# A change to a kernel

A Trainium2 kernel in raw Bass. Each change is traced through the code before it is run; then its result is given, and at the end why.

## The inputs

From the reference program:

~~~python
D_MODEL = 1024
BATCH = 1
SEQ = 512
DEPTH = 1
NORM_EPS = 1e-6
N_MOD = 6
RW_HEADS = 8
RW_HEAD_DIM = 64
RW_WIDTH = RW_HEADS * RW_HEAD_DIM
RW_DECAY_LORA = 64
RW_AAA_LORA = 64
RW_GATE_LORA = 128
RW_GN_EPS = 64e-5
RW_COLS = 3 * RW_WIDTH + RW_DECAY_LORA + RW_AAA_LORA + RW_GATE_LORA
NSA_HEADS = 8
NSA_KV_GROUPS = 2
NSA_HPG = NSA_HEADS // NSA_KV_GROUPS
NSA_HEAD_DIM = 64
NSA_WIDTH = NSA_HEADS * NSA_HEAD_DIM
NSA_KV_WIDTH = NSA_KV_GROUPS * NSA_HEAD_DIM
NSA_N_BRANCH = 3
NSA_COLS = NSA_WIDTH + 6 * NSA_KV_WIDTH + NSA_N_BRANCH * NSA_HEADS
CMP_LEN = 32
CMP_STRIDE = 16
CMP_RATIO = CMP_LEN // CMP_STRIDE
CMP_HIDDEN = 256
SEL_BLK = 64
SEL_RATIO = SEL_BLK // CMP_STRIDE
SEL_TOPN = 16
WINDOW = 512
Q_BLK = 128
ROPE_THETA = 10000.0
MASK_NEG = -1e30
SEL_FORCE = 1e9
N_BRANCHES = 2
MERGE_COLS = N_BRANCHES * D_MODEL
IN_COLS = RW_COLS + NSA_COLS + MERGE_COLS
N_EXPERT_GROUPS = 4
EXPERTS_PER_GROUP = 8
N_EXPERTS = N_EXPERT_GROUPS * EXPERTS_PER_GROUP
~~~

The reference program's inputs, by name, type and shape:

~~~text
x: float32 [1, 512, 1024]
c: float32 [1, 1024]
w_ada: float32 [1, 1024, 6144]
b_ada: float32 [1, 6144]
norm_mix_g: float32 [1, 1024]
w_in: float32 [1, 1024, 5144]
rwkv_mu: float32 [1, 1792]
rwkv_w0: float32 [1, 512]
rwkv_w2: float32 [1, 64, 512]
rwkv_a0: float32 [1, 512]
rwkv_a2: float32 [1, 64, 512]
rwkv_g2: float32 [1, 128, 512]
rwkv_kk: float32 [1, 512]
rwkv_ka: float32 [1, 512]
rwkv_rk: float32 [1, 8, 64]
rwkv_ln_w: float32 [1, 512]
rwkv_ln_b: float32 [1, 512]
cmp_pe_k: float32 [1, 32, 64]
cmp_w1_k: float32 [1, 2048, 256]
cmp_w2_k: float32 [1, 256, 64]
cmp_pe_v: float32 [1, 32, 64]
cmp_w1_v: float32 [1, 2048, 256]
cmp_w2_v: float32 [1, 256, 64]
p_rwkv: float32 [1, 512, 1024]
p_nsa: float32 [1, 512, 1024]
w_out: float32 [1, 1024, 1024]
norm_ffn_g: float32 [1, 1024]
w_router_grp: float32 [1, 1024, 4]
b_router_grp: float32 [1, 4]
w_router_exp: float32 [1, 1024, 32]
b_router_exp: float32 [1, 32]
moe_w_gate: float32 [1, 32, 1024, 512]
moe_w_up: float32 [1, 32, 1024, 512]
moe_w_down: float32 [1, 32, 512, 1024]
norm_final_g: float32 [1024]
~~~

## The kernel

This version passes the check below. Parts that the changes do not touch are left out, as marked.

~~~python
from contextlib import ExitStack
import numpy as np
import concourse.bass as bass
from concourse import mybir
P = 128
D = 1024
T = 512
NT = T // P
KD = D // P
RW = 512
HEADS = 8
HD = 64
CT = RW // P
RW_COLS = 3 * RW + 64 + 64 + 128
ZT_TILES = RW_COLS // P
# ... lines 16 to 24 left out
NPAIR = E // 2
# ... lines 26 to 29 left out
RP = 3
FRONT = 5
# ... lines 32 to 40 left out
def constants():
# ... lines 42 to 82 left out
    for k in sorted(parts, key=late):
# ... lines 84 to 86 left out
        cols.append(parts[k].astype(f))
    return np.concatenate(cols, 1), at, common
def stream_units(A):
    ada = A["w_ada"][0].rearrange("(p k) n -> p k n", k=KD)
    win = A["w_in"][0].rearrange("(p k) n -> p k n", k=KD)
    units = []
    def ada_unit(u):
# ... lines 94 to 102 stand in the diff
    ada_unit(5)
    win_unit("zr3", 1536, 256)
    ada_unit(6)
    win_unit("q", NSA0, 512)
# ... lines 107 to 111 left out
    for n in range(4):
        j, b = n // 2, n % 2
        win_unit(f"zg{b}{j}", GATE0 + D * b + 512 * j, 512)
        if n < 2:
            ada_unit(10 + n)
    for name in ("k", "v"):
        units.append((f"w1{name}", [(0, P, (16, 256), A[f"cmp_w1_{name}"][0].rearrange("(l q) f -> q l f", q=P))]))
    units.append(("p_rwkv", [(0, P, (4, D), A["p_rwkv"][0].rearrange("(j p) n -> p j n", j=4))]))
    p_nsa = A["p_nsa"][0].rearrange("(g j d) n -> g d j n", g=2, j=4)
    units.append(("p_nsa", [(HD * g, HD, (4, D), p_nsa[g]) for g in range(2)]))
    wo = A["w_out"][0].rearrange("(p k) n -> p k n", k=KD)
    for h in range(2):
        units.append((f"wo{h}", [(0, P, (4, D), wo[:, 4 * h:4 * h + 4, :])]))
    return units
def build(nc, A, out):
    consts_np, at, NC = constants()
# ... lines 128 to 134 stand in the diff
        arrived.append(total[where[n]])
        turn_of.append(fills[where[n]])
        fills[where[n]] += 1
    fills[R2 - 1] += 1
    fills[0] += 1
    with ExitStack() as top:
        stage_sems = []
        def sem(name):
            stage_sems.append(nc.alloc_semaphore(name))
            return stage_sems[-1]
# ... lines 145 to 148 left out
        def alloc(ctx, name, shape, dt=F32):
            return ctx.enter_context(nc.sbuf_tensor(name, shape, dt))
        def sb(name, shape, dt=F32):
            return alloc(top, name, shape, dt)
        ring = sb("ring", [P, RP, SLOT])
# ... lines 154 to 157 left out
        mod = sb("mod", [P, 6, D])
        mcol = sb("mcol", [P, 2, KD])
        ps = top.enter_context(nc.psum_tensor("ps", [P, 8, 512], F32))
        gates_dram = nc.dram_tensor("gates_dram", [2, T, D], F32).ap()
        mod_dram = nc.dram_tensor("mod_dram", [1, 2, D], F32).ap()
        u2_dram = nc.dram_tensor("u2_dram", [T, D], F32).ap()
        y_dram = nc.dram_tensor("y_dram", [2 * T, D], F32).ap()
        def C(name):
            a, b = at[name]
            return cst[:, a:b]
# ... lines 168 to 174 stand in the diff
            return ring_slot(where[index[name]])[:, 0:k * n].rearrange("p (k n) -> p k n", k=k)
        def need(eng, name):
            n = index[name]
            eng.wait_ge(unit_in[where[n]], arrived[n])
        def give_back(eng, name):
            eng.sem_inc(unit_free[where[index[name]]], 1)
        def load_units(eng, first, last):
            for n in range(first, last):
                if turn_of[n]:
# ... lines 184 to 190 stand in the diff
                        at_ += k * w
        def warm(pe, n=8):
            for _ in range(n):
                pe.matmul(ps[:, 7, :], C("ident"), cst[:, 0:T], start=True, stop=True)
# ... lines 195 to 224 left out
        stage1 = top.enter_context(ExitStack())
        crow = alloc(stage1, "crow", [P, KD])
        csil = alloc(stage1, "csil", [P, KD])
        csig = alloc(stage1, "csig", [P, KD])
        bada = alloc(stage1, "bada", [12, 512])
        bcol = alloc(stage1, "bcol", [P, 2, KD])
        gcol = alloc(stage1, "gcol", [P, KD])
        scol = alloc(stage1, "scol", [P, 2, KD])
        n1s = alloc(stage1, "n1s", [P, 4, NT])
        uT = alloc(stage1, "uT", [P, KD, T])
        acc = alloc(stage1, "acc", [P, 2, 512])
# ... lines 236 to 265 left out
        s_c, s_h, s_small = sem("s_c"), sem("s_h"), sem("s_small")
        s_csig, s_dve, s_bf, s_par, s_parT = sem("s_csig"), sem("s_dve"), sem("s_bf"), sem("s_par"), sem("s_parT")
        s_acc, s_modp, s_mod, s_zp, s_ze, s_zbz, s_shift = (sem(f"s_{x}") for x in
            "acc modp mod zp ze zbz shift".split())
        c_ld, c_pe, c_kc, c_blk, c_g1, c_th, c_h, c_kT, c_dve, c_v0 = (
            sem(f"c_{n}") for n in "ld pe kc blk g1 th h kT dve v0".split())
        c_fill = sem("c_fill")
        s_gd = [sem(f"s_gd{n}") for n in range(2)]
        (w_ld, w_th, w_kk, w_sq, w_ss, w_lp, w_e, w_rk, w_use, w_b, w_A, w_rn, w_pool, w_job,
         w_jobA, w_jobD) = (
            sem(f"w_{n}") for n in "ld th kk sq ss lp e rk use b A rn pool job jobA jobD".split())
# ... lines 277 to 282 stand in the diff
        ztiles += [("q", "q", i, 0) for i in range(NT)]
        ztiles += [("T", "kcvc", ZT_TILES + t, P * t) for t in range(2)]
        ztiles += [("kv", "kv", i, 0) for i in range(NT)]
        ztiles += [("gl", None, i, 0) for i in range(NT)]
        zg0 = len(ztiles)
        ztiles += [("zg", f"zg{b}{j}", i, 0) for j in range(2) for b in range(2) for i in range(NT)]
        last_of = {u: n for n, (_, u, _, _) in enumerate(ztiles) if u}
        ada_at, u, now = [], 4, 0
        for _, name, _, _ in ztiles:
            ada_at.append([])
            now = index[name] if name else now
            while u < 12 and index[f"ada{u}"] < now + RP - 1:
                ada_at[-1].append(u)
# ... lines 296 to 301 left out
        job_at = {(kind, c): k for k, (_, kind, c) in enumerate(jobs)}
        by_act = [sum(kind in "HVWAU" for _, kind, _ in jobs[:k + 1]) for k in range(len(jobs))]
        by_dve = [sum(kind in "SBPKC" for _, kind, _ in jobs[:k + 1]) for k in range(len(jobs))]
# ... lines 305 to 309 left out
                                    ((18, 20, 22, 28), (19, 21, 23, 29), (18, 20, 22, 28)))
        with nc.Block() as block:
            @block.sync
# ... lines 313 to 320 stand in the diff
                sp.wait_ge(s_ze, 20)
                for parity in range(2):
                    for g in range(2):
                        sp.dma_start(kc2[HD * parity:HD * parity + HD, :, g, 0:T - parity],
                                     kcvc[HD * g:HD * g + HD, :, parity:T]).then_inc(c_kc, 16)
                load_units(sp, index["w1k"], index["w1v"] + 1)
# ... lines 327 to 329 left out
            def _(pool):
                link = Chain(pool, w_pool)
                pool.dma_start(gcol[:, :], A["norm_mix_g"][0].rearrange("(p k) -> p k", k=KD)).then_inc(s_small, 16)
                pool.dma_start(bcol[:, :, :], A["b_ada"][0, 0:2 * D].rearrange("(s p k) -> p s k", s=2, k=KD))\
# ... lines 334 to 337 left out
                for name in ("rwkv_mu", "rwkv_w0", "rwkv_a0", "rwkv_kk", "rwkv_ka"):
                    v = A[name].rearrange("a (t p) -> (a t) p", p=P)
                    pool.dma_start(parr[row:row + v.shape[0], :], v).then_inc(s_par, 16)
# ... lines 341 to 346 stand in the diff
                pool.dma_start(lora[0:HD, :], A["rwkv_w2"][0]).then_inc(w_ld, 16)
                pool.dma_start(lora[HD:P, :], A["rwkv_a2"][0]).then_inc(w_ld, 16)
                for n, name in enumerate(("k", "v")):
# ... lines 350 to 374 left out
                for i in range(NT):
                    pool.wait_ge(s_ze, 21 + i)
                    for b in range(2):
                        k = kv[:, i, 256 * b:256 * b + 128].rearrange("p (h d) -> p h d", d=32)
                        kh = kv[:, i, 256 * b:256 * b + 128].rearrange("p (g c d) -> p g c d", c=2, d=32)
                        t, s_ = (rope_k[:, x_, :].rearrange("p (h d) -> p h d", d=32) for x_ in range(2))
                        th, sh = (rope_k[:, x_, :].rearrange("p (g c d) -> p g c d", c=2, d=32) for x_ in range(2))
# ... lines 382 to 386 left out
                        link(pool.tensor_tensor(kh[:, :, 1, :], th[:, :, 1, :], sh[:, :, 0, :], ALU.add))
# ... lines 388 to 390 left out
                for n in range(2):
                    for half in range(2):
                        for g in range(2):
                            src = kc2[:, n, g, :].rearrange("p (m r x) -> p r m x", r=8, x=2)
                            link(pool.tensor_tensor(blk[n][:, 8 * half:8 * half + 8, g, :],
                                                    src[:, :, half:half + NCMP, 0],
                                                    peT[:, n, 8 * half:8 * half + 8].unsqueeze(2)
                                                    .to_broadcast([P, 8, NCMP]), ALU.add))
                    pool.sem_inc(c_blk, 1)
                pool.wait_ge(c_ld, 96)
            @block.scalar
# ... lines 402 to 417 stand in the diff
                    act.wait_ge(x_T, n + 1)
                    act.activation(uT[:, 4 * b:4 * b + 4, P * i:P * i + P],
                                   ps[:, n % 4, :].rearrange("p (k t) -> p k t", k=4), ACT.Copy).then_inc(x_ev, 1)
                act.wait_ge(s_parT, 1)
                act.activation(par[:, :], ps[:, 6, 0:34], ACT.Copy).then_inc(s_mod, 1)
                nshift = 0
                for n, (kind, _, i, _) in enumerate(ztiles):
                    act.wait_ge(s_zp, n + 1)
                    src = ps[:, n % 4, :]
                    if kind == "T" and i < ZT_TILES:
# ... lines 428 to 431 left out
                        dst = zb[:, nshift % 2, 1:T + 1]
                        nshift += 1
                    elif kind == "T":
                        dst = kcvc[:, i - ZT_TILES, :]
                    elif kind == "gl":
                        dst, src = glog[:, i, :], ps[:, n % 4, 0:24]
                    elif kind == "zg":
                        m = n - zg0
                        if m >= 2:
                            act.wait_ge(s_gd[m % 2], 16 * (m // 2))
                        if m == 0:
                            act.wait_ge(w_job, job_at["P", 0] + 1)
# ... lines 444 to 450 stand in the diff
                        act.dma_start(gates_dram[b, P * i:P * i + P, 512 * j:512 * j + 512], gst[:, m % 2, :])\
                            .then_inc(s_gd[m % 2], 16)
                    if 5 <= n < 5 + CT:
# ... lines 454 to 458 left out
                    if n == zg0:
                        act.wait_ge(s_ze, zg0)
                        act.activation(gate[:, :, :], glog[:, :, :], ACT.Sigmoid).then_inc(c_th, 1)
# ... lines 462 to 464 left out
                    if n == 14:
                        act.wait_ge(s_shift, 14)
                        act.activation(zrT[:, 13, :], zrT[:, 13, :], ACT.Sigmoid).then_inc(w_th, 1)
                    for k, kind, c in jobs_after(n, "HVWA"):
                        act.wait_ge(w_job, k + 1)
                        if kind == "H":
                            act.activation(norms[:, :], side(k)[0:HEADS, :], ACT.Sqrt).then_inc(w_jobA, 1)
                        elif kind == "V":
                            act.activation(vt[:, :, P * c:P * c + P], side(k).rearrange("p (i d) -> p i d", i=NT),
                                           ACT.Copy).then_inc(w_jobA, 1)
# ... lines 475 to 479 left out
                        else:
                            if c:
                                act.wait_ge(w_b, c)
                            act.activation(av[:, :], side(k), ACT.Sigmoid, bias=par[:, 18 + c:19 + c]).then_inc(w_jobA, 1)
                    if n in exp_at:
# ... lines 485 to 490 left out
                        act.activation(ee[:, :], logp[:, :], ACT.Exp, scale=DK).then_inc(w_e, 1)
                        lp = chunks(logp[:, :])
                        act.activation(chunks(ei[:, :]), lp[:, :, 1:], ACT.Exp, scale=-DK).then_inc(w_e, 1)
                        act.activation(e0s[:, c % 2, :], lp[:, :, 0], ACT.Exp, scale=-DK).then_inc(w_e, 1)
                    for u in ada_later[n]:
                        act.wait_ge(s_modp, u + 1)
                        act.activation(mod[:, u // 2, 512 * (u % 2):512 * (u % 2) + 512], ps[:, 4 + u % 2, :],
                                       ACT.Copy).then_inc(s_mod, 1)
                for n in range(2):
                    act.wait_ge(c_g1, n + 1)
                    act.activation(h2, h1, ACT.Tanh, scale=float(np.sqrt(2 / np.pi))).then_inc(c_th, 1)
            @block.vector
            def _(dve):
                link = Chain(dve, s_dve)
                dve.wait_ge(s_csig, 1)
                link(dve.tensor_tensor(csil[:, :], crow[:, :], csig[:, :], ALU.mult))
                dve.sem_inc(s_csil, 1)
                def ada(u):
                    need(dve, f"ada{u}")
                    w = slot(f"ada{u}", KD, 512)
                    a = acc[:, u % 2, :]
                    if u >= 2:
                        dve.wait_ge(s_modp, u - 1)
                    link(dve.tensor_scalar(a, w[:, 0, :], csil[:, 0:1], None, ALU.mult))
                    for k in range(1, KD):
# ... lines 516 to 551 stand in the diff
                    dve.wait_ge(w_jobA, by_act[job_at["W", c]])
                    for i in range(NT):
                        link(dve.tensor_tensor_scan(wtab[:, P * i:P * i + P], C("ones"),
                                                    sg[:, c % 2, P * i:P * i + P], 0.0, ALU.mult, ALU.add))
# ... lines 556 to 561 left out
                    dve.sem_inc(w_lp, 1)
# ... lines 563 to 581 left out
                def compressed_hidden(k, c):
                    pp = side(k)[:, 0:4 * NCMP]
                    if c == 0:
                        dve.wait_ge(s_modp, 12)
# ... lines 586 to 589 left out
                    dve.sem_inc(w_jobD, 1)
# ... lines 591 to 612 left out
                for n in range(len(ztiles) + 1):
                    kind, name, i, _ = ztiles[n] if n < len(ztiles) else ("end", None, 0, 0)
                    if kind == "T" and i < ZT_TILES:
                        dve.wait_ge(s_ze, n + 1)
# ... lines 617 to 625 left out
                    if n == 10:
                        dve.wait_ge(w_jobA, by_act[job_at["H", 0]])
                        link(dve.tensor_scalar(norms[:, :], norms[:, :], 1e-12, None, ALU.max))
                        dve.reciprocal(norms[:, :], norms[:, :]).then_inc(w_rn, 1)
                    for k, what, c in jobs_after(n - 1, "SBPKC"):
                        dve.wait_ge(w_job, k + 1)
                        if what == "P":
# ... lines 633 to 635 left out
                            dve.sem_inc(c_pe, 1)
# ... lines 637 to 651 left out
                    if zg0 + 4 <= n < zg0 + 4 + NT:
                        m = n - zg0 - 4
                        dve.wait_ge(s_ze, 15 + m)
                        x_ = q[:, m, :].rearrange("p (h d) -> p h d", d=32)
                        xh = q[:, m, :].rearrange("p (g c d) -> p g c d", c=2, d=32)
                        t, s_ = (v.rearrange("p (h d) -> p h d", d=32) for v in (zd[:, 0:512], wtab[:, :]))
                        th, sh = (v.rearrange("p (g c d) -> p g c d", c=2, d=32) for v in (zd[:, 0:512], wtab[:, :]))
# ... lines 659 to 661 left out
                        link(dve.tensor_tensor(s_, x_, sin, ALU.mult))
                        link(dve.tensor_tensor(xh[:, :, 0, :], th[:, :, 0, :], sh[:, :, 1, :], ALU.subtract))
                        link(dve.tensor_tensor(xh[:, :, 1, :], th[:, :, 1, :], sh[:, :, 0, :], ALU.add))
            @block.tensor
            def _(pe):
                pe.wait_ge(s_const, 16)
                pe.wait_ge(s_c, 32)
                def spread_mod(u):
                    pe.wait_ge(s_acc, u + 1)
                    pe.wait_ge(s_mod, max(u, 5))
# ... lines 672 to 699 stand in the diff
                    for b in range(2):
                        n = 2 * i + b
                        if n >= 4:
                            pe.wait_ge(x_ev, n - 3)
                        for k in range(4):
                            ins = pe.transpose(ps[:, n % 4, P * k:P * k + P], xv[:, 4 * b + k, :], C("ident"))
                        ins.then_inc(x_T, 1)
                def side_job(k, kind, c):
# ... lines 708 to 744 left out
                    elif kind == "C":
# ... lines 746 to 750 left out
                                                start=(t == 0), stop=(t == 1))
                    else:
                        pe.wait_ge(w_rk, c + 1)
                        for i in range(NT):
# ... lines 755 to 780 stand in the diff
                for n, (kind, name, i, c0) in enumerate(ztiles):
                    if name and name != "zr0":
# ... lines 783 to 797 stand in the diff
                        else:
                            w = slot(name, KD, 512)[:, k, :]
                            if kind == "q":
                                w = w.rearrange("p (g j d) -> p j g d", g=2, j=4)
                            ins = pe.matmul(ps[:, n % 4, :], uT[:, k, P * i:P * i + P], w, start=(k == 0), stop=(k == KD - 1))
                    ins.then_inc(s_zp, 1)
                    if name and last_of[name] == n:
                        pe.wait_ge(s_zp, n + 1)
                        give_back(pe, name)
                    for u in ada_later[n]:
                        spread_mod(u)
                    if 6 <= n < 6 + CT:
# ... lines 810 to 816 left out
                        if c == CT - 1:
                            pe.wait_ge(w_ss, CT)
                            pe.sem_inc(w_job, 1)
# ... lines 820 to 839 left out
        (a_bf, a_qT, a_q, a_kT, a_k, a_sc, a_dve, a_cad, a_csub, a_cex, a_cp, a_cT, a_cTe, a_S, a_mx, a_ex, a_rc, a_scl, a_TR,
         a_evD, a_evA, a_PV, a_o, a_oe) = (
            sem(f"a_{n}") for n in ("bf qT q kT k sc dve cad csub cex cp cT cTe S mx ex rc scl TR "
                                    "evD evA PV o oe").split())
        a_col = sem("a_col")
        items = [(j, i, b) for j in range(CT) for i in (3, 0, 2, 1) for b in range(2)]
        NI = len(items)
        GI = NI // CT
# ... lines 848 to 850 left out
        with nc.Block() as block:
            @block.sync
            def _(sp):
# ... lines 854 to 859 left out
            def _(pool):
                for t in range(NI):
                    j, i, _ = items[t]
# ... lines 863 to 870 left out
            def _(dve):
# ... lines 872 to 884 left out
                def compressed(step):
                    for g in range(2):
                        if step == 0:
# ... lines 888 to 891 left out
                            dve.sem_inc(a_cad, 1)
# ... lines 893 to 906 left out
                for t in range(NI + LAG):
# ... lines 908 to 913 left out
                    if 1 <= t <= NI:
                        dve.wait_ge(a_ex, t)
                        dve.reciprocal(rsum[:, (t - 1) % 4, :], rsum[:, (t - 1) % 4, :]).then_inc(a_rc, 1)
# ... lines 917 to 925 left out
            def _(act):
                for i in range(NT):
                    act.wait_ge(a_qT, i + 1)
                    act.activation(qT[:, :, P * i:P * i + P], ps[:, i, :].rearrange("p (j t) -> p j t", j=CT),
                                   ACT.Copy, scale=HD ** -0.5).then_inc(a_q, 1)
                for t in range(NI + LAG + 2):
                    if t < NI:
# ... lines 933 to 936 left out
                        for g in range(2):
                            ins = act.activation(prob[t % 4][:, g, 0:n], ps[:, 2 * (t % 2) + g, 0:n], ACT.Exp,
                                                 bias=mx[:, t % 4, g:g + 1], accum_out=rsum[:, t % 4, g:g + 1])
# ... lines 940 to 945 left out
                    if 0 <= e < NI and e % 2 == 1:
# ... lines 947 to 949 left out
                        act.activation(probT[e % 2][:, :, 0:rows_of(e)], ps[:, 4:6, 0:rows_of(e)], ACT.Copy).then_inc(a_evA, 1)
                    if t == 7:
                        act.wait_ge(a_cT, 1)
                        act.activation(pcT[:, :, :], ps[:, 4:6, :], ACT.Copy).then_inc(a_cTe, 1)
                    o = (t - LAG - 1) // GI - 1
                    if o >= 0 and (t - LAG - 1) % GI == 0:
                        act.wait_ge(a_o, o + 1)
                        act.activation(ynT[:, o, :], ps[:, 6 + o % 2, :], ACT.Copy).then_inc(a_oe, 1)
            @block.tensor
            def _(pe):
# ... lines 960 to 1001 left out
                def weighted(t):
                    j, i, b = items[t]
                    evicted(t)
                    first, last = t % GI == 0, t % GI == GI - 1
# ... lines 1006 to 1053 left out
        q_ld, q_yc, q_sq, q_v, q_s, q_yb, q_done = (sem(f"q_{n}") for n in "ld yc sq v s yb done".split())
# ... lines 1055 to 1088 left out
        def norm_root(act, i):
            act.wait_ge(q_v, i + 1)
            act.activation(hs_[:, i, :], hv[:, i, :], ACT.Sqrt).then_inc(q_s, 1)
# ... lines 1092 to 1108 left out
        g_gr, g_ge, g_ldA, g_ldP, g_xf0, g_xt0, g_x0, g_x0e, g_lm, g_t1, g_t1e, g_x, g_xe, g_xt, g_xte = (
            sem(f"g_{n}") for n in "gr ge ldA ldP xf0 xt0 x0 x0e lm t1 t1e x xe xt xte".split())
        g_ng, g_ne = sem("g_ng"), sem("g_ne")
        g_t2, g_t2e, g_x2, g_x2e = (sem(f"g_{n}") for n in "t2 t2e x2 x2e".split())
        g_kb, g_kbe, g_w, g_we, g_u, g_ue, g_y, g_ye, g_s, g_se, g_dve, g_pool = (
            sem(f"g_{n}") for n in "kb kbe w we u ue y ye s se dve pool".split())
# ... lines 1115 to 1138 left out
        with nc.Block() as block:
            @block.sync
            def _(sp):
# ... lines 1142 to 1146 left out
            def _(pool):
# ... lines 1148 to 1177 left out
            def _(dve):
# ... lines 1179 to 1204 left out
                def w_out(c):
# ... lines 1206 to 1209 left out
                    dve.sem_inc(g_we, 1)
                def state_out(c):
# ... lines 1212 to 1221 left out
                    dve.sem_inc(g_se, 1)
# ... lines 1223 to 1262 left out
            def _(act):
                def lower(c):
# ... lines 1265 to 1268 left out
                    act.activation(ld[c % 2][r, :, :, :], gb[c % 2][r, :, :, 1, 0:HD], ACT.Copy).then_inc(g_ldA, 1)
                lower(0)
                lower(1)
                for k in range(2):
                    for q_ in range(2):
                        n = 2 * k + q_
                        act.wait_ge(g_ng, n + 1)
                        act.activation(nsa_kept(n + 2), ps[:, (0, 1, 6, 0)[n], :], ACT.Copy).then_inc(g_ne, 1)
                        act.wait_ge(g_x0, 2 * k + q_ + 1)
                        act.activation(xm[q_][:, :, :, :], wide8(2 + q_), ACT.Copy).then_inc(g_x0e, 1)
                    for n in range(1, NLV + 1):
                        for q_ in range(2):
                            act.wait_ge(g_x, nth(k, q_, n))
                            act.activation(xm[q_][:, :, :, :], wide8(2 + q_), ACT.Copy).then_inc(g_xe, 1)
                            act.wait_ge(g_xt, nth(k, q_, n))
                            if n < NLV:
                                act.activation(xt[q_][:, :, :, :], wide8(4 + q_), ACT.Copy).then_inc(g_xte, 1)
# ... lines 1286 to 1298 left out
                    for c in (2 * k, 2 * k + 1):
                        for m in range(2):
                            act.wait_ge(g_kb, 2 * c + m + 1)
                            act.activation(kb[:, m, :], ps[:, 6 + m, :], ACT.Copy).then_inc(g_kbe, 1)
                        act.wait_ge(g_u, c + 1)
                        act.activation(usb, ps[:, 2, :].rearrange("p (h d) -> p h d", h=HEADS), ACT.Copy).then_inc(g_ue, 1)
# ... lines 1305 to 1317 left out
            def _(pe):
                ident = C("ident")
                ar = zrT[:, :, :].rearrange("p t (c n) -> p t c n", c=NT)
                def gram(c, of, m, banks):
                    for j in range(2):
                        ct = 2 * m + j
                        for p_ in range(2):
                            r = halves[p_]
                            src = bt[r, ct, P * c:P * c + P] if of == "b" else zrT[r, 4 + ct, P * c:P * c + P]
# ... lines 1327 to 1405 left out
                def recur(c):
# ... lines 1407 to 1414 left out
                    for m in range(2):
                        for ct in range(CT):
                            src = (zrT[:, 4 + ct, P * c:P * c + P], bt[:, ct, P * c:P * c + P])[m]
# ... lines 1418 to 1465 left out
        q_g, q_fin, q_dve, q_pool = (sem(f"q_{n}") for n in "g fin dve pool".split())
        with nc.Block() as block:
            @block.gpsimd
            def _(pool):
                norm_bonus(pool, Chain(pool, q_pool), NT - 1)
            @block.scalar
            def _(act):
# ... lines 1473 to 1475 left out
            def _(dve):
# ... lines 1477 to 1491 left out
            def _(pe):
# ... lines 1493 to 1511 left out
        uT = alloc(top, "uT2", [P, KD, T])
# ... lines 1513 to 1526 left out
        (m_yT, m_yTe, m_p, m_mg, m_mT, m_mTe, m_o, m_h, m_dve, m_h0, m_g, m_wr, m_lg, m_bias, m_wg) = (
            sem(f"m_{n}") for n in "yT yTe p mg mT mTe o h dve h0 g wr lg bias wg".split())
        m_gt = [sem(f"m_gt{n}") for n in range(2)]
        n2s = alloc(top, "n2s", [P, 4, NT])
        xss2, xms2, xrt2, xrs2 = (n2s[:, n, :] for n in range(4))
        n2_sq, n2_ms, n2_rt, n2_rs, n2_u, n2_row, n2_T, n2_ev = (sem(f"n2_{n}") for n in "sq ms rt rs u row T ev".split())
        scratch = uT[:, :, :].rearrange("p k t -> p (k t)")
        used = [0]
        def rb(name, shape, dt=F32):
# ... lines 1536 to 1606 left out
        def load_expert(eng, kind, b):
            for half in range(2):
                s_, turns = place_of(kind, b, half)
# ... lines 1610 to 1619 left out
                src = dn[e_] if kind == "d" else gu["gu".index(kind)][e_]
                eng.dma_start(expert_slot(s_, 4 if kind == "d" else KD), src).then_inc(unit_in[s_], 16)
        def need_expert(eng, kind, b):
            out = []
            for half in range(2):
                s_, turns = place_of(kind, b, half)
# ... lines 1626 to 1642 left out
        def further(eng, first, body, last=None):
# ... lines 1644 to 1655 left out
        with nc.Block() as block:
            @block.sync
            def _(sp):
# ... lines 1659 to 1682 left out
                for kind, b in late_units:
                    for c in range(2):
                        for half in range(2):
                            s_, turns = place_of(kind, b, half)
# ... lines 1687 to 1696 left out
                for q_ in range(2):
                    sp.wait_ge(y_st[q_], 16 * (NPAIR // 2 - q_))
                    s_, turns = place_of("g", NPAIR - 1, q_)
# ... lines 1700 to 1703 left out
                def first():
# ... lines 1705 to 1721 left out
            def _(pool):
# ... lines 1723 to 1756 left out
                def first():
# ... lines 1758 to 1772 left out
            def _(act):
# ... lines 1774 to 1816 left out
                def first():
# ... lines 1818 to 1833 left out
            def _(dve):
# ... lines 1835 to 1920 left out
                link(dve.tensor_tensor_scan(ovi[:, :], C("ones")[:, 0:E], nov[:, :], 0.0, ALU.mult, ALU.add))
# ... lines 1922 to 2025 left out
                def first():
# ... lines 2027 to 2051 left out
                def last():
# ... lines 2053 to 2073 left out
            def _(pe):
                ident = C("ident")
                for n in range(NT):
                    src = yr(n)
# ... lines 2078 to 2081 left out
                def turned(m):
                    for b in range(2):
# ... lines 2084 to 2087 left out
                        src = mg[:, m, :].rearrange("t (p k) -> t k p", k=KD)
# ... lines 2089 to 2178 left out
                def tokens(b):
                    pe.wait_ge(x_in[b % 2], 16 * (b // 2) + 16)
                    wait(pe, e_xe, b)
                    src = xg[:, b % 2, :].rearrange("t (p k) -> t k p", k=KD)
# ... lines 2183 to 2201 left out
                def hidden(b):
                    pe.wait_ge(e_hd, b + 1)
                    wait(pe, e_he, b)
                    src = hd.rearrange("t (p j) -> t j p", j=4)
# ... lines 2206 to 2240 left out
                def first():
                    pe.wait_ge(e_y, 2 * NPAIR)
                    pe.wait_ge(e_xe, NPAIR)
                def body(v):
                    pe.wait_ge(v_x, 16 * v + 16)
                    src = xg[:, 0, :].rearrange("t (p k) -> t k p", k=KD)
# ... lines 2247 to 2257 left out
                    src = hd.rearrange("t (p j) -> t j p", j=4)
# ... lines 2259 to 2274 left out
                def last():
# ... lines 2276 to 2313 left out
~~~

## The check

Each version is built for the chip and then run in the instruction-level simulator with its race detector on. The run must end, and the outputs must be finite and agree with the reference within bounds. A version can fail by a data race, a semaphore race, a deadlock, NaN or inf, wrong values, a read of memory that it has not written, or a refusal by the build. The simulator fills memory that was never written with NaN and refuses most reads of bytes that still belong to an earlier tile.

## Change 1, to the kernel above

~~~diff
--- before.py
+++ after.py
@@ -94,9 +94,13 @@
         units.append((f"ada{u}", [(0, P, (KD, 512), ada[:, :, 512 * u:512 * u + 512])]))
     def win_unit(name, c0, n):
         units.append((name, [(0, P, (KD, n), win[:, :, c0:c0 + n])]))
-    for u in range(4):
-        units.append((f"ada{u}", [(0, P, (1, 2 * D), ada[:, 2 * u + h:2 * u + h + 1, 0:2 * D]) for h in range(2)]))
+    def rows_unit(name, u, c0):
+        units.append((f"{name}{u}", [(0, P, (1, D), ada[:, 4 * u + h:4 * u + h + 1, c0:c0 + D]) for h in range(4)]))
+    for u in range(2):
+        rows_unit("sc", u, D)
     units.append(("zr0", [(0, P, (4, 512), win[:, 4 * h:4 * h + 4, 0:512]) for h in range(2)]))
+    for u in range(2):
+        rows_unit("sh", u, 0)
     win_unit("zr1", 512, 512)
     ada_unit(4)
     win_unit("zr2", 1024, 512)
@@ -128,7 +132,7 @@
     units = stream_units(A)
     index = {name: n for n, (name, _) in enumerate(units)}
     NU = len(units)
-    where = [n % RP for n in range(NU - 2)] + [RP, RP + 1]
+    where = [0, 2, 1, 0, 2] + [n % RP for n in range(FRONT, NU - 2)] + [RP, RP + 1]
     total, arrived, fills, turn_of = [0] * R, [], [0] * R, []
     for n, (_, parts) in enumerate(units):
         total[where[n]] += 16 * len(parts) if n >= FRONT else 0
@@ -168,7 +172,7 @@
         unit_in = [nc.alloc_semaphore(f"unit_in{s}") for s in range(R)]
         unit_free = [nc.alloc_semaphore(f"unit_free{s}") for s in range(R)]
         s_const = sem("s_const")
-        s_part = [sem(f"s_part{n}") for n in range(2 * FRONT)]
+        s_part = [[sem(f"s_part{n}_{m}") for m in range(len(units[n][1]))] for n in range(FRONT)]
         def ring_slot(s_):
             return ring[:, s_, :] if s_ < RP else more[0][:, s_ - RP, :] if s_ < R2 else more[s_ - R2 + 1]
         def slot(name, k, n):
@@ -184,7 +188,7 @@
                     eng.wait_ge(unit_free[where[n]], turn_of[n])
                 at_ = 0
                 for m, (p0, np_, (k, w), src) in enumerate(units[n][1]):
-                    landed = s_part[2 * n + m] if n < FRONT else unit_in[where[n]]
+                    landed = s_part[n][m] if n < FRONT else unit_in[where[n]]
                     eng.dma_start(ring_slot(where[n])[p0:p0 + np_, at_:at_ + k * w].rearrange("p (k n) -> p k n", k=k), src)\
                        .then_inc(landed, 16)
                     if n < FRONT:
@@ -277,6 +281,9 @@
         junk1 = ps[:, 6:8, :].rearrange("p b n -> p (b n)")
         s_ak, s_pk, s_csil = sem("s_ak"), sem("s_pk"), sem("s_csil")
         acc1 = early[:, 0:2 * D]
+        warm_root = alloc(stage1, "warm_root", [P, 1])
+        first_shift = alloc(stage1, "first_shift", [P, 4])
+        s_u3, s_wa, s_wz, s_rb = (sem(f"s_{n}") for n in "u3 wa wz rb".split())
         x_sq, x_ms, x_rt, x_rs, x_sc, x_T, x_ev, s_u1 = (sem(f"x_{n}") for n in "sq ms rt rs sc T ev u1".split())
         xss, xms, xrt, xrs = (n1s[:, n, :] for n in range(4))
         ztiles = [("T", f"zr{t // 4}", t, P * (t % 4)) for t in range(ZT_TILES)]
@@ -313,8 +320,8 @@
             def _(sp):
                 sp.dma_start(crow[:, :], A["c"][0].rearrange("(p k) -> p k", k=KD)).then_inc(s_c, 16)
                 sp.dma_start(bada[:, :], A["b_ada"].rearrange("a (u n) -> (a u) n", n=512)).then_inc(s_c, 16)
+                sp.dma_start(x, A["x"][0].rearrange("(i p) d -> p i d", p=P)).then_inc(s_h, 16)
                 sp.dma_start(cst[:, :], A["consts"][:, 0:NC]).then_inc(s_const, 16)
-                sp.dma_start(x, A["x"][0].rearrange("(i p) d -> p i d", p=P)).then_inc(s_h, 16)
                 load_units(sp, 0, index["w1k"])
                 sp.wait_ge(w_use, CT)
                 sp.wait_ge(w_b, CT)
@@ -341,6 +348,9 @@
                     row += v.shape[0]
                 pool.dma_start(parr[row:row + CT, :], A["rwkv_rk"][0].rearrange("(t h) d -> t (h d)", h=2))\
                     .then_inc(s_par, 16)
+                for i in range(NT):
+                    pool.wait_ge(x_rs, i + 1)
+                    pool.tensor_scalar(x[:, i, :], x[:, i, :], xrs[:, i:i + 1], None, ALU.mult).then_inc(x_sc, 1)
                 pool.wait_ge(x_ev, 2 * NT)
                 pool.dma_start(late[:, :], A["consts"][:, NC:NC + NL]).then_inc(w_ld, 16)
                 pool.dma_start(spread[:, :], A["consts"][0:HEADS, NC + NL:NC + NL + RW]).then_inc(w_ld, 16)
@@ -402,16 +412,19 @@
             def _(act):
                 act.wait_ge(s_c, 32)
                 act.activation(csig[:, :], crow[:, :], ACT.Sigmoid).then_inc(s_csig, 1)
+                act.wait_ge(s_csig, 1)
+                act.activation(warm_root[:, :], csig[:, 0:1], ACT.Sqrt)
+                def root(i):
+                    act.wait_ge(x_ms, i + 1)
+                    act.activation(xrt[:, i:i + 1], xms[:, i:i + 1], ACT.Sqrt).then_inc(x_rt, 1)
                 act.wait_ge(s_h, 16)
                 for i in range(NT):
                     if i:
                         act.wait_ge(x_sq, i)
                     act.activation(junk1, x[:, i, :], ACT.Square, accum_out=xss[:, i:i + 1]).then_inc(x_sq, 1)
-                act.wait_ge(x_ms, 1)
-                act.activation(xrt, xms, ACT.Sqrt).then_inc(x_rt, 1)
-                act.wait_ge(x_rs, 1)
-                for i in range(NT):
-                    act.activation(x[:, i, :], x[:, i, :], ACT.Copy, scale=xrs[:, i:i + 1]).then_inc(x_sc, 1)
+                    if i:
+                        root(i - 1)
+                root(NT - 1)
                 act.wait_ge(s_const, 16)
                 for n in range(2 * NT):
                     i, b = n // 2, n % 2
@@ -444,7 +457,11 @@
                         dst = gst[:, m % 2, :]
                     else:
                         dst = (q if kind == "q" else kv)[:, i, :]
-                    act.activation(dst, src, ACT.Sigmoid if kind == "zg" else ACT.Copy).then_inc(s_ze, 1)
+                    if n < 4:
+                        act.wait_ge(s_rb, 1)
+                        act.activation(dst, src, ACT.Identity, bias=first_shift[:, n:n + 1]).then_inc(s_ze, 1)
+                    else:
+                        act.activation(dst, src, ACT.Sigmoid if kind == "zg" else ACT.Copy).then_inc(s_ze, 1)
                     if kind == "zg":
                         j, b = m // 8, m // 4 % 2
                         act.wait_ge(s_ze, n + 1)
@@ -516,36 +533,67 @@
                         link(dve.scalar_tensor_tensor(a, w[:, k, :], csil[:, k:k + 1], a, ALU.mult, ALU.add))
                     give_back(dve, f"ada{u}")
                     dve.sem_inc(s_acc, 1)
-                for k in range(KD):
-                    dve.wait_ge(s_part[k], 16)
-                    w = slot(f"ada{k // 2}", 2, 2 * D)[:, k % 2, :]
-                    if k == 0:
-                        dve.tensor_scalar(acc1[:, :], w, csil[:, 0:1], None, ALU.mult).then_inc(s_ak, 1)
+                def piece(name, k):
+                    dve.wait_ge(s_part[index[f"{name}{k // 4}"]][k % 4], 16)
+                    return slot(f"{name}{k // 4}", 4, D)[:, k % 4, :]
+                def x_root(i):
+                    dve.wait_ge(x_sq, i + 1)
+                    dve.tensor_scalar(xms[:, i:i + 1], xss[:, i:i + 1], 1.0 / D, 1e-6, ALU.mult, ALU.add).then_inc(x_ms, 1)
+                    dve.wait_ge(x_rt, i + 1)
+                    dve.reciprocal(xrs[:, i:i + 1], xrt[:, i:i + 1]).then_inc(x_rs, 1)
+                def scale_row(k):
+                    w, a = piece("sc", k), acc1[:, D:2 * D]
+                    if k == 1:
+                        dve.tensor_scalar(a, w, csil[:, k:k + 1], None, ALU.mult).then_inc(s_ak, 1)
                     else:
-                        n = D if k % 2 else 2 * D
-                        dve.wait_ge(s_ak, k)
-                        dve.scalar_tensor_tensor(acc1[:, 0:n], w[:, 0:n], csil[:, k:k + 1], acc1[:, 0:n], ALU.mult, ALU.add)\
-                            .then_inc(s_ak, 1)
-                    if k == 1:
-                        dve.wait_ge(x_sq, NT)
-                        dve.tensor_scalar(xms, xss, 1.0 / D, 1e-6, ALU.mult, ALU.add).then_inc(x_ms, 1)
-                        dve.wait_ge(x_rt, 1)
-                        dve.reciprocal(xrs, xrt).then_inc(x_rs, 1)
-                dve.wait_ge(s_ak, KD)
-                dve.sem_inc(s_acc, 4)
+                        dve.wait_ge(s_ak, k // 2)
+                        dve.scalar_tensor_tensor(a, w, csil[:, k:k + 1], a, ALU.mult, ALU.add).then_inc(s_ak, 1)
+                x_root(0)
+                x_root(1)
+                scale_row(1)
+                x_root(2)
+                x_root(3)
+                for k in (3, 5, 7):
+                    scale_row(k)
+                dve.wait_ge(s_ak, KD // 2)
                 dve.wait_ge(s_const, 16)
                 dve.tensor_copy(ones_bf[:, :], C("ones")).then_inc(s_bf, 1)
                 dve.tensor_copy(strict_bf[:, :], C("strict")).then_inc(s_bf, 1)
+                def columns(s_):
+                    dve.wait_ge(s_modp, 4 - 2 * s_)
+                    link(dve.tensor_tensor(scol[:, s_, :], ps[:, 4, KD * s_:KD * s_ + KD], bcol[:, s_, :], ALU.add))
                 dve.wait_ge(s_small, 48)
-                dve.wait_ge(s_modp, 4)
-                link(dve.tensor_tensor(scol[:, :, :], ps[:, 4, 0:2 * KD].rearrange("p (s k) -> p s k", s=2), bcol[:, :, :],
-                                       ALU.add))
+                columns(1)
                 link(dve.scalar_tensor_tensor(scol[:, 1, :], scol[:, 1, :], 1.0, gcol[:, :], ALU.add, ALU.mult))
                 dve.sem_inc(s_mod, 4)
                 dve.wait_ge(x_ev, 2 * NT)
                 for k in range(KD):
-                    dve.tensor_scalar(uT[:, k, :], uT[:, k, :], scol[:, 1, k:k + 1], scol[:, 0, k:k + 1], ALU.mult, ALU.add)\
-                        .then_inc(s_u1, 1)
+                    dve.tensor_scalar(uT[:, k, :], uT[:, k, :], scol[:, 1, k:k + 1], None, ALU.mult).then_inc(s_u1, 1)
+                for k in range(KD):
+                    w, a = piece("sh", k), acc1[:, 0:D]
+                    if k == 0:
+                        link(dve.tensor_scalar(a, w, csil[:, 0:1], None, ALU.mult))
+                    else:
+                        link(dve.scalar_tensor_tensor(a, w, csil[:, k:k + 1], a, ALU.mult, ALU.add))
+                    if k % 4 == 3:
+                        give_back(dve, f"sh{k // 4}")
+                dve.sem_inc(s_acc, 4)
+                columns(0)
+                for m in range(2):
+                    dve.wait_ge(s_part[index["zr0"]][m], 16)
+                w, a = slot("zr0", KD, 512), acc[:, 1, :]
+                link(dve.tensor_scalar(a, w[:, 0, :], scol[:, 0, 0:1], None, ALU.mult))
+                for k in range(1, KD):
+                    link(dve.scalar_tensor_tensor(a, w[:, k, :], scol[:, 0, k:k + 1], a, ALU.mult, ALU.add))
+                dve.sem_inc(s_wa, 1)
+                dve.wait_ge(s_wz, 1)
+                dve.tensor_copy(first_shift[:, :], ps[:, 5, 0:4]).then_inc(s_rb, 1)
+                for k in range(KD):
+                    if k < KD - 1:
+                        dve.wait_ge(s_u3, k + 1)
+                    else:
+                        dve.wait_ge(s_zp, 4)
+                    dve.tensor_scalar(uT[:, k, :], uT[:, k, :], scol[:, 0, k:k + 1], None, ALU.add).then_inc(s_u1, 1)
                 dve.wait_ge(s_mod, 5)
                 link(dve.tensor_scalar(omka[:, :], par[:, 26:30], -1.0, 1.0, ALU.mult, ALU.add))
                 def scan_and_key(c):
@@ -672,28 +720,34 @@
                     pe.matmul(ps[:, 4 + u % 2, :], C("ones"), acc[:, u % 2, :], start=True, stop=False)
                     pe.matmul(ps[:, 4 + u % 2, :], C("ident")[0:12, u:u + 1].to_broadcast([12, P]), bada[:, :],
                               start=False, stop=True).then_inc(s_modp, 1)
-                def column(u, k, lhs, rhs, first, last):
-                    r = slice(HD * (u % 2), HD * (u % 2) + HD)
-                    return pe.matmul(ps[r, 4, KD * (u // 2) + k:KD * (u // 2) + k + 1], lhs, rhs, start=first, stop=last)
-                def column_rows(u):
-                    pe.wait_ge(s_part[2 * u + 1], 16)
-                    w = slot(f"ada{u}", 2, 2 * D)[:, 1, :]
+                def column(s_, h, k, lhs, rhs, first, last):
+                    return pe.matmul(ps[HD * h:HD * h + HD, 4, KD * s_ + k:KD * s_ + k + 1], lhs, rhs, start=first, stop=last)
+                def column_row(r):
+                    pe.wait_ge(s_part[index[f"sc{r // 4}"]][r % 4], 16)
+                    w = slot(f"sc{r // 4}", 4, D)[:, r % 4, :]
                     for k in range(KD):
                         for h in range(2):
-                            ins = column(2 + h, k, w[:, D + 512 * h + k:D + 512 * h + 512:KD], csil[:, 2 * u + 1:2 * u + 2],
-                                         u == 0 and k == 0, False)
+                            ins = column(1, h, k, w[:, 512 * h + k:512 * h + 512:KD], csil[:, r:r + 1], r == 0 and k == 0, False)
                     ins.then_inc(s_pk, 1)
-                def ada_back(u):
-                    pe.wait_ge(s_pk, u + 1)
+                def scales_back(u):
+                    pe.wait_ge(s_pk, 2 * u + 2)
                     pe.wait_ge(s_ak, 2 * u + 2)
-                    give_back(pe, f"ada{u}")
+                    give_back(pe, f"sc{u}")
                 def column_sums(s_):
-                    pe.wait_ge(s_ak, KD - s_)
+                    if s_:
+                        pe.wait_ge(s_ak, KD // 2)
+                    else:
+                        pe.wait_ge(s_acc, 4)
                     for k in range(KD):
                         for h in range(2):
-                            ins = column(2 * s_ + h, k, acc1[:, D * s_ + 512 * h + k:D * s_ + 512 * h + 512:KD],
-                                         C("ones")[:, 0:1], False, s_ == 0 and k == KD - 1)
+                            ins = column(s_, h, k, acc1[:, D * s_ + 512 * h + k:D * s_ + 512 * h + 512:KD],
+                                         C("ones")[:, 0:1], s_ == 0 and k == 0, k == KD - 1)
                     ins.then_inc(s_modp, 2)
+                def first_sums():
+                    pe.wait_ge(s_wa, 1)
+                    for t in range(4):
+                        ins = pe.matmul(ps[:, 5, t:t + 1], acc[:, 1, P * t:P * t + P], C("ones")[:, 0:1], start=True, stop=True)
+                    ins.then_inc(s_wz, 1)
                 def x_turned(i):
                     pe.wait_ge(x_sc, i + 1)
                     xv = x[:, i, :].rearrange("t (p k) -> t k p", k=KD)
@@ -755,26 +809,23 @@
                             ins = pe.matmul(side(k)[:, 2 * i:2 * i + 2], tmp[:, c % 2, P * i:P * i + P], C("headsel"),
                                             start=True, stop=True)
                     ins.then_inc(w_job, 1)
-                for _ in range(6):
+                for _ in range(2):
                     pe.matmul(ps[:, 5, :], C("ident"), cst[:, 0:T], start=True, stop=True)
                 pe.wait_ge(s_csil, 1)
-                column_rows(0)
-                ada_back(0)
+                column_row(0)
+                x_turned(0)
+                column_row(2)
+                x_turned(1)
+                scales_back(0)
+                x_turned(2)
+                column_row(4)
+                x_turned(3)
                 pe.wait_ge(s_par, 96)
                 pe.wait_ge(x_sq, NT)
                 pe.transpose(ps[:, 6, 0:34], parr[:, :], C("ident")[0:34, 0:34]).then_inc(s_parT, 1)
-                x_turned(0)
-                x_turned(1)
-                column_rows(1)
-                ada_back(1)
-                x_turned(2)
-                x_turned(3)
-                column_rows(2)
-                ada_back(2)
+                column_row(6)
                 column_sums(1)
-                column_rows(3)
-                column_sums(0)
-                ada_back(3)
+                scales_back(1)
                 pe.wait_ge(x_ev, 2 * NT)
                 pe.wait_ge(s_small, 48)
                 pe.wait_ge(s_mod, 5)
@@ -783,15 +834,23 @@
                         need(pe, name)
                     if n >= 4:
                         pe.wait_ge(s_ze, n - 3)
+                    if n == 2:
+                        column_sums(0)
+                    elif n == 3:
+                        first_sums()
                     for k in range(KD):
                         if n == 0:
                             pe.wait_ge(s_u1, k + 1)
                             if k % 4 == 0:
-                                pe.wait_ge(s_part[2 * index["zr0"] + k // 4], 16)
+                                pe.wait_ge(s_part[index["zr0"]][k // 4], 16)
+                        elif n == 4:
+                            pe.wait_ge(s_u1, KD + k + 1)
                         if kind == "T":
                             w = 256 if name in ("zr3", "kcvc") else 512
                             ins = pe.matmul(ps[:, n % 4, :], slot(name, KD, w)[:, k, c0:c0 + P], uT[:, k, :],
                                             start=(k == 0), stop=(k == KD - 1))
+                            if n == 3 and k < KD - 1:
+                                ins.then_inc(s_u3, 1)
                         elif kind == "gl":
                             ins = pe.matmul(ps[:, n % 4, 0:24], uT[:, k, P * i:P * i + P], wgl[:, k, :],
                                             start=(k == 0), stop=(k == KD - 1))
~~~

### Trace

1. Hunks in order.
   - Units: `ada0..3` become `sc0, sc1, zr0, sh0, sh1`, indices 0 to 4.
   - `where` starts `[0, 2, 1, 0, 2]`.
   - `s_part` becomes per unit and part: 4+4+2+4+4 = 18 semaphores, 10 before. `load_units` follows it.
   - New `warm_root`, `first_shift`, `s_u3`, `s_wa`, `s_wz`, `s_rb`.
   - SP loads `x` before `cst`.
   - Pool normalises `x`, incrementing `x_sc`.
   - ACT takes roots per column and evicts tiles 0 to 3 by Identity with a bias.
   - DVE runs per-column norms, odd scale rows, shift rows, a weighted sum of `zr0` in `acc[:, 1]`, then the late shift add into `uT`.
   - PE: `column`, `column_row`, `scales_back`, `column_sums`, `first_sums` in banks 4 and 5; new start order; insertions at n = 0, 2, 3, 4.

2. Ring turns. Slot 0 holds sc0, sh0, ada4 (index 6) with turns 0, 1, 2. Slot 2 holds sc1, sh1, zr1 (index 5) with turns 0, 1, 2. Slot 1 holds zr0, then zr2 (index 7) with turns 0, 1. PE frees sc0 and sc1, DVE frees sh0 and sh1, PE frees zr0. Each later increment on a slot needs the previous load, which itself waited for the earlier increment. Mixed engines on `unit_free` are therefore ordered. A unit is 4·1024 = 4096 floats, equal to KD·512, so the size matches.

3. Is a slot freed too soon? `scales_back(0)` waits `s_pk` 2 (rows 0, 2) and `s_ak` 2 (rows 1, 3), which is all of sc0. `scales_back(1)` waits 4 and 4. In `scale_row`, k=1 makes `s_ak` 1; k=3 waits 1, k=5 waits 2, k=7 waits 3. sh0 is freed after the linked k=3 and sh1 after k=7. DVE also reads zr0, but PE waits `s_wa` 1 in `first_sums` before tile 3, and frees zr0 only after tile 3. No early refill.

4. Norm path. ACT square(0) gives `x_sq` 1; square(1) waits 1; `root(0)` waits `x_ms` 1 from `x_root(0)`; DVE takes `x_rt` 1 and makes `x_rs` 1. Last: square(3), root(2), root(3) waiting `x_ms` 4. DVE only interposes `scale_row(1)`, which needs a front load. Pool overwrites `x[:, i, :]` after `x_rs` i+1, which follows square i. Other columns of `xss` and other rows of `x` are disjoint. The pointer scalar and operands on Pool are all SBUF. PE waits `x_sc` i+1, incremented only by Pool. Closed.

5. Start of PE. `x_turned(2)` with n=4 waits `x_ev` 1; ACT reaches its evictions after root(3), with no need for later PE work. `x_turned(3)`, n=7, waits `x_ev` 4. The bank 6 transpose keeps its `x_sq` NT wait against `junk1`. ACT's `par` copy comes after its evictions and meets `s_parT`. No cycle.

6. Bank 4, scale half. `start` at r=0, k=0 for each h clears bits in quadrants 0,1 and then 2,3. Columns 9 to 15 overwrite at row 0 and add at rows 2, 4, 6. `column_sums(1)` adds the odd rows, with start false for s_=1. Column d = 512h + 8m + k lands at partition 64h+m, so d = 8p+k, the layout of `bcol` and `uT`. `s_modp` becomes 2; `columns(1)` waits 4−2 = 2.

7. Could `column_sums(0)` destroy scales or collide with DVE? Its k=0 start clears bits, not data, as the Trainium skill's PSUM page states; its eight columns each receive one matmul, so overwriting is right. PE has passed `s_mod` 5, sent after DVE's linked scale read. `columns(0)` waits `s_modp` 4. `spread_mod(4)` next writes bank 4, but needs `s_acc` 5, produced by DVE after `columns(0)`. At zr0 `now` is 2, so ada4 (6 < 4 is false) is not spread there; at zr1, 6 < 7 holds. Ordered.

8. Shift arithmetic. Tile 0 uses `uT` scaled only, through `s_u1` 1 to 8. `acc[:, 1]` holds Σ_k W[8p+k, c]·shift. Four matmuls against ones fill `ps[:, 5, t]`, each start clearing bits but preserving earlier columns. `first_shift[:, n]` is thus the missing term for output rows 128n+p, added before any hidden consumer sees `dst`. Identity with a per-partition bias gives 1·in + bias. Values agree.

9. Is there a loop between ACT, DVE and PE here? ACT tile 0 waits `s_rb`, which needs `s_wz` before tile 3. PE tiles 0 to 3 have no `s_ze` wait. DVE shift rows need sh0 and sh1, whose slots PE freed before tile 0. `column_sums(0)` at n=2 waits `s_acc` 4, which DVE reaches after its eight multiplies. At n=4 PE waits `s_ze` 1, available after `s_rb`. It runs through.

10. `uT` rewrite. DVE k=0 waits `s_u3` 1 and k=6 waits 7, set by tile 3's matmuls; k=7 waits `s_zp` 4. The TensorE page states matmuls complete in program order, so tiles 0 to 2 have also finished with that row. The earlier multiply is ordered through tile 0's `s_u1` wait. Tile 4 waits `s_u1` 9 up to 16. Both write/read directions are covered.

11. `acc[:, 1]` reuse: ada(5) follows DVE's `s_wz` wait. Bank 5 reuse by `spread_mod(5)` follows PE's `s_ze` 1 wait, hence `s_rb`. `s_modp` still totals 4+8 = 12 for the `compressed_hidden` wait.

12. `acc1` lies in `early`, and its shift half now lives until tile 2, past `s_mod` 5. ACT writes no tile before `s_rb`. Pool's writes in lines 350 to 374 are left out; nothing printed overwrites it. `late` already had no order with the old `column_sums(0)`. SBUF growth is about 20 bytes and semaphores grow by 12; neither total can be formed.

13. Forecast: no fault in the printed lines. The riskiest access is the in-place shift add to `uT` beside tile 3, closed by `dve.wait_ge(s_u3, k + 1)` and `dve.wait_ge(s_zp, 4)`. What remains is the unseen sharing of `early` and the space totals.

Verdict before the run: it passes the check (chance of passing: 84 in 100).

### Result

The version passed the check. It also gave the right result on a Trainium2 chip.

## Why change 1 passed

A near version deadlocked:

~~~text
DeadlockException: Deadlock detected!
simulate(): machine quiescent with 42 timeline(s) still parked — deadlock:
  core 0 I-1323: parked on SemWait { wait: SyncWait { sync_type: semaphore, id: 185, ant_name: Some("s_wa"), wait_mode: sem_ge_imm, wait_value: Some(1), wait_reg: None }, receive_overhead_ns: 29 }
  core 0 I-165: parked on SemWait { wait: SyncWait { sync_type: semaphore, id: 180, ant_name: Some("w_jobD"), wait_mode: sem_ge_imm, wait_value: Some(1), wait_reg: None }, receive_overhead_ns: 8 }
[cut]
~~~

From that version to this one:

~~~diff
--- before.py
+++ after.py
@@ -835,5 +835,7 @@
                     if n >= 4:
                         pe.wait_ge(s_ze, n - 3)
-                    if n == 3:
+                    if n == 2:
+                        column_sums(0)
+                    elif n == 3:
                         first_sums()
                     for k in range(KD):
~~~

The most fragile place is the shift half of the modulation columns, now computed between tiles 1 and 2. DVE issues `dve.sem_inc(s_acc, 4)`. It then blocks in `columns(0)` on `dve.wait_ge(s_modp, 4 - 2 * s_)`, which is 4 for `s_` = 0. `column_sums(1)` gave 2. The other 2 come from `column_sums(0)`, called at `if n == 2:`. `first_sums()` at n = 3 waits for `s_wa` 1, which DVE sends only after `columns(0)` and the weighted sum of `zr0`.

The near version has no `column_sums(0)` call. `s_modp` therefore stays at 2, DVE never reaches `dve.sem_inc(s_wa, 1)`, and PE stops in `first_sums()`. The message shows exactly that wait: `s_wa`, value 1. The `w_jobD` wait is likely downstream of the same stall.

The deciding rule comes from the code: every awaited total needs its producer issued on its engine ahead of any wait there that depends on the result. With the call in place, `column_sums(0)` waits only for `s_acc` 4, reached after `uT` is scaled and the shift rows are summed. Its start matmuls clear written bits, not data, as the Trainium skill's PSUM page says. The scale columns were already read before `s_mod` reached 5.

The trace in hindsight. The forecast was right. Steps 7 and 9 decided it: `columns(0)` needs `s_modp` 4, and `column_sums(0)` at n = 2 supplies the second 2 before `first_sums` waits for `s_wa`. The recount agrees: 18 part semaphores against 10, 12 more in all, about 20 bytes, and `s_modp` ending at 12. Step 12 left two doubts on omitted lines: the sharing of `early` and the space totals. The pass settles that the build accepts the space and that the simulator found no race there. The correct chip result is a separate observation and does not prove that order.

To carry over. When a computation is split and half of it moves into a later loop, add up each awaited semaphore total and check that its producing call stands before the first wait on the same in-order engine that depends on it.
